# A change to a kernel

A Trainium2 kernel in Tile. Each change is traced through the code before it is run; then its result is given, and at the end why.

## The inputs

From the reference program:

~~~python
D_MODEL = 1024
BATCH = 1
SEQ = 256
DEPTH = 1
ATT_HEADS = 8
ATT_HEAD_DIM = D_MODEL // ATT_HEADS
ATT_WIDTH = ATT_HEADS * ATT_HEAD_DIM
MOBA_BLOCK = 256
MOBA_TOPK = 3
Q_CHUNK = 16
REL_BUCKETS = 32
REL_MAX_DIST = 128
ML_HEADS = 4
ML_HEAD_DIM = D_MODEL // ML_HEADS
ML_WIDTH = ML_HEADS * ML_HEAD_DIM
ML_CHUNK = 64
CONV_WIDTH = 4
EPS = 1e-6
NEG_INF = -1e30
SPLIT = [ATT_WIDTH] * 4 + [ML_WIDTH] * 5 + [ML_HEADS, ML_HEADS] + [D_MODEL, D_MODEL]
D_IN = sum(SPLIT)
SPLIT_IDX = tuple(int(i) for i in np.cumsum(SPLIT)[:-1])
kernel_name = 'moba_mlstm_gated_hybrid'
_drawn_inputs = setup_inputs
def setup_inputs(seed: int = 0) -> dict:
    key = jax.random.key(seed)
    ks = jax.random.split(key, 18)
    f32 = jnp.float32
    def nrm(k, shape, s):
        return jax.random.normal(k, shape, f32) * s
    D = D_MODEL
    return {
        'x': nrm(ks[0], (BATCH, SEQ, D), 1.0),
        'c': nrm(ks[1], (BATCH, D), 1.0),
        'w_ada': nrm(ks[2], (DEPTH, D, 3 * D), 0.5 * D ** -0.5),
        'b_ada': nrm(ks[3], (DEPTH, 3 * D), 0.02),
        'norm_w': 1.0 + nrm(ks[4], (DEPTH, D), 0.02),
        'w_in': nrm(ks[5], (DEPTH, D, D_IN), D ** -0.5),
        'q_norm_w': 1.0 + nrm(ks[6], (DEPTH, ATT_HEAD_DIM), 0.02),
        'k_norm_w': 1.0 + nrm(ks[7], (DEPTH, ATT_HEAD_DIM), 0.02),
        'rel_bias': nrm(ks[8], (REL_BUCKETS, ATT_HEADS), 0.5),
        'conv_w': nrm(ks[9], (DEPTH, CONV_WIDTH, 2 * ML_WIDTH), CONV_WIDTH ** -0.5),
        'conv_b': nrm(ks[10], (DEPTH, 2 * ML_WIDTH), 0.02),
        'b_igate': nrm(ks[11], (DEPTH, ML_HEADS), 0.1),
        'b_fgate': jnp.linspace(3.0, 6.0, ML_HEADS, dtype=f32)[None, :] + nrm(ks[12], (DEPTH, ML_HEADS), 0.1),
        'ml_norm_w': 1.0 + nrm(ks[13], (DEPTH, ML_WIDTH), 0.02),
        'w_att_proj': nrm(ks[14], (DEPTH, ATT_WIDTH, D), ATT_WIDTH ** -0.5),
        'w_ml_proj': nrm(ks[15], (DEPTH, ML_WIDTH, D), ML_WIDTH ** -0.5),
        'w_out': nrm(ks[16], (DEPTH, D, D), D ** -0.5),
    }
def setup_inputs(seed=0):
    import zlib
    import numpy as np
    out = dict(_drawn_inputs(seed))
    spreads = {}
    factors = {'b_ada': 3.751,
     'norm_w': 8.0,
     'q_norm_w': 8.0,
     'k_norm_w': 8.0,
     'rel_bias': 2.821,
     'conv_b': 8.0,
     'b_igate': 8.0,
     'ml_norm_w': 8.0}
    for name, (base, spread) in spreads.items():
        noise = np.random.default_rng([zlib.crc32(name.encode()), seed]).standard_normal(out[name].shape)
        drawn = base * np.exp(spread * noise) if base else spread * noise
        out[name] = __import__('jax').numpy.asarray(drawn.astype(out[name].dtype))
    for name, factor in factors.items():
        out[name] = (out[name] * factor).astype(out[name].dtype)
    return out
~~~

## The kernel

This version passes the check below.

~~~python
import math
from contextlib import ExitStack
import concourse.bass as bass
import concourse.tile as tile
from concourse import mybir
from concourse._compat import with_exitstack
from concourse.masks import make_identity
F32 = mybir.dt.float32
F32R = mybir.dt.float32r
AF = mybir.ActivationFunctionType
OP = mybir.AluOpType
AX = mybir.AxisListType
D = 1024
S = 256
KT = 8
AH, AD = 8, 128
MH, MD = 4, 256
EPS = 1e-6
NEG = -1e30
BUCKETS = 32
COL = dict(qa=0, ka=1024, va=2048, za=3072, qm=4096, km=5120, vm=6144, zm=7168, om=8192,
           ig=9216, fg=9220, ga=9224, gm=10248)
D_IN = 11272
P_NW, P_SH, P_SC, P_CB, P_ML, P_QN, P_KN, P_CW, P_C, P_G, NPRM = 0, 8, 16, 24, 40, 48, 49, 50, 114, 122, 123
P1_LOADS = "A0 A1 W0 A2 W1 A3 W2 A4 W3 A5 W4 A6 W5 A7 W6 W7".split()
P1_STEPS = ("C0 O0 H0 L2 C1 W0 O1 H1 M0 L2 C2 W1 O2 H2 M1 L2 C3 W2 O3 H3 M2 L2 S0 C4 W3 O4 H4 M3 L2 C5 W4 O5 H5 M4 "
            "L2 C6 W5 O6 H6 M5 L2 C7 W6 O7 H7 M6 W7 M7").split()
def rel_bucket_starts():
    first, ratio = BUCKETS // 2, math.log(128 / (BUCKETS // 2))
    out = []
    for dist in range(S):
        if dist < first:
            out.append(dist)
        else:
            out.append(min(first + int(math.log(dist / first) / ratio * (BUCKETS - first) + 1e-9),
                           BUCKETS - 1))
    return out
@with_exitstack
def tile_hybrid(ctx: ExitStack, tc: tile.TileContext, x, params, rel_t, w_gates, ada_mod, ada_gate,
                b_gate, w_in, w_att_proj, w_ml_proj, w_out, out):
    nc = tc.nc
    PS = bass.MemoryType.PSUM
    x2 = x.rearrange("o (t p) d -> p (o t) d", p=128)
    o2 = out.rearrange("o (t p) d -> p (o t) d", p=128)
    win = w_in.rearrange("o (k p) n -> p (o k) n", p=128)
    watt = w_att_proj.rearrange("o (k p) n -> p (o k) n", p=128)
    wml = w_ml_proj.rearrange("o (k p) n -> p (o k) n", p=128)
    wout = w_out.rearrange("o (k p) n -> p (o k) n", p=128)
    consts = ctx.enter_context(tc.tile_pool(name="consts", bufs=1))
    rawp = ctx.enter_context(tc.tile_pool(name="rawp", bufs=6))
    dram = ctx.enter_context(tc.tile_pool(name="dram", bufs=1, space=bass.MemoryType.DRAM))
    ctx.enter_context(tc.manual_schedule())
    ident = consts.tile([128, 128], F32, name="ident")
    ones = consts.tile([128, 128], F32, name="ones")
    prm = consts.tile([128, NPRM], F32, name="prm")
    relT = consts.tile([AH, BUCKETS], F32, name="relT")
    rvec = consts.tile([AH, 384], F32, name="rvec")
    gw = consts.tile([128, KT, 36], F32, name="gw")
    gwh = consts.tile([128, KT, 36], F32R, name="gwh")
    gwl = consts.tile([128, KT, 36], F32R, name="gwl")
    gateb = consts.tile([128, D], F32, name="gateb")
    hTh = consts.tile([128, KT, S], F32R, name="hTh")
    hTl = consts.tile([128, KT, S], F32R, name="hTl")
    Ab = consts.tile([128, KT], F32, name="Ab")
    Bb = consts.tile([128, KT], F32, name="Bb")
    b1 = consts.tile([128, KT], F32, name="b1")
    mhalf = consts.tile([128, 16], F32, name="mhalf")
    qns = consts.tile([128, 1], F32, name="qns")
    ssx = consts.tile([128, 2], F32, name="ssx")
    rsx = consts.tile([128, 2], F32, name="rsx")
    rvd = dram.tile([32, AH, 384], F32, name="rvd")
    cp = prm[:, P_C:P_C + KT]
    bgt = prm[:36, P_G:P_G + 1]
    p1 = ExitStack()
    ph = p1.enter_context(tc.tile_pool(name="ph1", bufs=1, reuse_waits="tile"))
    pp = p1.enter_context(tc.tile_pool(name="ps1", bufs=1, space=PS))
    xt = ph.tile([128, 2, D], F32, name="xt")
    xnT = ph.tile([128, KT, S], F32, name="xnT")
    for t in range(2):
        nc.sync.dma_start(xt[:, t], x2[:, t])
    nc.scalar.dma_start(prm, params)
    make_identity(nc, ident)
    nc.vector.memset(ones, 1.0)
    nc.vector.memset(mhalf, -0.5)
    nc.gpsimd.memset(rvec, NEG)
    adat, acc, wrow, wsp = {}, {}, {}, {}
    def load_ada(k):
        t = ph.tile([128, KT, 2, 128], F32, name="adat", bufs=3)
        for j in range(0, KT, 4):
            nc.sync.dma_start(t[:, j:j + 4], ada_mod[k, :, j:j + 4])
        adat[k] = t
    def load_row(k):
        t = rawp.tile([128, 2048], F32, name="raw")
        nc.sync.dma_start(t[:, :1536], win[:, k, 0:1536])
        wrow[k] = t
    def chain(k):
        t = adat[k]
        a = ph.tile([128, 2, 128], F32, name="acc", bufs=2)
        nc.vector.tensor_scalar(a, t[:, 0], cp[:, 0:1], None, op0=OP.mult)
        for j in range(1, KT):
            nc.vector.scalar_tensor_tensor(a, t[:, j], cp[:, j:j + 1], a, op0=OP.mult, op1=OP.add)
        acc[k] = a
    def colsum(k):
        pc = pp.tile([128, 2, 1], F32, name="aux1", bufs=2)
        for s in range(2):
            nc.tensor.matmul(pc[:, s], acc[k][:, s], ones[:, 0:1], start=True, stop=True)
        acc[k] = pc
    def modulate(k):
        pc = acc[k]
        kc = slice(k, k + 1)
        nc.scalar.activation(Ab[:, kc], pc[:, 1], AF.Identity, scale=prm[:, P_NW + k:P_NW + k + 1], bias=b1[:, kc])
        nc.scalar.activation(Bb[:, kc], pc[:, 0], AF.Identity, bias=prm[:, P_SH + k:P_SH + k + 1])
        hf = ph.tile([128, S], F32, name="hf", bufs=2)
        nc.scalar.activation(hTh[:, k], xnT[:, k], AF.Identity, scale=Ab[:, kc], bias=Bb[:, kc])
        nc.gpsimd.tensor_scalar(hf, xnT[:, k], Ab[:, kc], Bb[:, kc], op0=OP.mult, op1=OP.add)
        nc.gpsimd.tensor_tensor(hTl[:, k], hf, hTh[:, k].bitcast(F32), op=OP.subtract)
    def split_row(k):
        h = ph.tile([128, 1536], F32R, name="wrh", bufs=3)
        l = ph.tile([128, 1536], F32R, name="wrl", bufs=3)
        w = wrow[k]
        nc.scalar.copy(h[:, :512], w[:, :512])
        nc.scalar.copy(h[:, 512:], w[:, 512:1536])
        for c0, e in ((0, nc.vector), (512, nc.gpsimd), (1024, nc.gpsimd)):
            cs = slice(c0, c0 + 512)
            e.tensor_tensor(l[:, cs], w[:, cs], h[:, cs].bitcast(F32), op=OP.subtract)
        wsp[k] = (h, l)
    pm = [pp.tile([128, 2, 512], F32, name=f"pm{i}") for i in range(3)]
    def mm_row(k):
        h, l = wsp[k]
        for ch in range(3):
            cs = slice(ch * 512, (ch + 1) * 512)
            for t in range(2):
                a, b = hTh[:, k, t * 128:(t + 1) * 128], hTl[:, k, t * 128:(t + 1) * 128]
                o = pm[ch][:, t]
                nc.tensor.matmul(o, a, h[:, cs], start=k == 0, stop=False)
                nc.tensor.matmul(o, a, l[:, cs], start=False, stop=False)
                nc.tensor.matmul(o, b, h[:, cs], start=False, stop=k == KT - 1)
    lp = [0]
    def next_loads(n):
        while n and lp[0] < len(P1_LOADS):
            (load_ada if P1_LOADS[lp[0]][0] == "A" else load_row)(int(P1_LOADS[lp[0]][1]))
            lp[0] += 1
            n -= 1
    next_loads(4)
    sq = ph.tile([128, D], F32, name="sq")
    for t in range(2):
        nc.scalar.activation(sq, xt[:, t], AF.Square, accum_out=ssx[:, t:t + 1])
        nc.gpsimd.tensor_scalar(rsx[:, t:t + 1], ssx[:, t:t + 1], 1.0 / D, EPS, op0=OP.mult, op1=OP.add)
        nc.gpsimd.tensor_tensor(rsx[:, t:t + 1], rsx[:, t:t + 1], mhalf[:, 0:1], op=OP.pow)
    nc.vector.scalar_tensor_tensor(b1, prm[:, P_SC:P_SC + 8], 1.0, prm[:, P_NW:P_NW + 8], op0=OP.add, op1=OP.mult)
    nc.vector.tensor_scalar(qns, prm[:, P_QN:P_QN + 1], AD ** -0.5, None, op0=OP.mult)
    nc.vector.tensor_scalar(xt[:, 0], xt[:, 0], rsx[:, 0:1], None, op0=OP.mult)
    nc.scalar.activation(xt[:, 1], xt[:, 1], AF.Copy, scale=rsx[:, 1:2])
    for kp in range(4):
        pa = pp.tile([128, 2, 256], F32, name="aux1", bufs=2)
        for kk in range(2):
            for t in range(2):
                k = 2 * kp + kk
                nc.tensor.transpose(pa[:, kk, t * 128:(t + 1) * 128], xt[:, t, k * 128:(k + 1) * 128], ident)
        nc.scalar.copy(xnT[:, 2 * kp:2 * kp + 2, :], pa)
    nc.scalar.dma_start(gw, w_gates.rearrange("(k p) n -> p k n", p=128))
    nc.scalar.dma_start(relT, rel_t)
    def small_prep():
        bk = rel_bucket_starts()
        for b in range(BUCKETS):
            ds_ = [d for d in range(S) if bk[d] == b]
            m0, m1 = 255 - max(ds_), 255 - min(ds_) + 1
            nc.gpsimd.tensor_copy(rvec[:, m0:m1], relT[:, b:b + 1].to_broadcast([AH, m1 - m0]))
        nc.gpsimd.dma_start(rvd.rearrange("b h m -> h b m"), rvec[:, None, :].to_broadcast([AH, 32, 384]))
        nc.scalar.copy(gwh, gw)
        nc.vector.tensor_tensor(gwl, gw, gwh.bitcast(F32), op=OP.subtract)
    for step in P1_STEPS:
        op, k = step[0], int(step[1])
        if op == "L":
            next_loads(k)
        elif op == "S":
            small_prep()
        else:
            dict(C=chain, O=colsum, H=modulate, W=split_row, M=mm_row)[op](k)
    chunks = []
    def seg(kind, src, c0, name, stat=None):
        for hf in range(2):
            chunks.append(dict(kind=kind, src=src, c0=c0, half=hf, name=name, stat=stat))
    chunks.append(dict(kind="tok", src=win, c0=COL["ka"], half=1, name="ka", stat=None))
    seg("tok", win, COL["va"], "va")
    seg("ws", win, COL["za"], "za")
    seg("ws", win, COL["qm"], "qm")
    seg("ws", win, COL["km"], "km")
    seg("ws", watt, 0, "att", "ya")
    seg("tok", win, COL["zm"], "zm")
    seg("tok", win, COL["vm"], "vm")
    seg("tok", win, COL["om"], "om")
    seg("ws", win, COL["ga"], "ga")
    seg("ws", win, COL["gm"], "gm")
    seg("ws", wml, 0, "ml", "ym")
    seg("tok", wout, 0, "out", "y")
    NCH = len(chunks)
    NG = 4 * NCH
    C = {}
    for i, ch in enumerate(chunks):
        C[ch["name"], ch["half"]] = i
    def done(name, half):
        return 4 * (C[name, half] + 1)
    loads = []
    raw_of = {}
    last_use = {}
    def add_load(fn):
        loads.append(fn)
        return len(loads) - 1
    def raw_tile():
        return rawp.tile([128, 2048], F32, name="raw")
    rawt = {}
    def mk_single(q):
        def f():
            t = raw_tile()
            v = t.rearrange("p (k n) -> p k n", k=4)
            nc.sync.dma_start(v, win[:, 4 * q:4 * q + 4, COL["ka"] + 512:COL["ka"] + 1024])
            return v
        return f
    def mk_pair(src, c0, kp):
        def f():
            t = raw_tile()
            v = t.rearrange("p (k n) -> p k n", k=2)
            nc.sync.dma_start(v, src[:, 2 * kp:2 * kp + 2, c0:c0 + 1024])
            return v
        return f
    GSEG = ("att", "zm", "vm", "om")
    gate_loads = []
    for i, ch in enumerate(chunks):
        if i == 0:
            for q in range(2):
                li = add_load(mk_single(q))
                for g in (2 * q, 2 * q + 1):
                    raw_of[g] = (li, slice(2 * (g % 2), 2 * (g % 2) + 2), slice(0, 512))
                last_use[li] = 2 * q + 1
        elif ch["half"] == 0:
            if ch["name"] in GSEG:
                gate_loads.append(add_load(mk_pair(ada_gate, 0, len(gate_loads))))
            for kp in range(4):
                li = add_load(mk_pair(ch["src"], ch["c0"], kp))
                for hf in range(2):
                    raw_of[4 * (i + hf) + kp] = (li, slice(0, 2), slice(hf * 512, hf * 512 + 512))
                last_use[li] = 4 * (i + 1) + kp
    xload = add_load(lambda: None)
    issued = [0]
    def issue(n):
        while issued[0] < min(n, len(loads) - 1):
            rawt[issued[0]] = loads[issued[0]]()
            issued[0] += 1
    issue(6)
    p1.close()
    hl = ctx.enter_context(tc.tile_pool(name="hl", bufs=1, reuse_waits="tile"))
    ps = ctx.enter_context(tc.tile_pool(name="ps", bufs=1, space=PS, reuse_waits="tile"))
    SL = {}
    def slot(tag, shape, dt, name):
        return hl.tile(shape, dt, name=name, tag=tag, bufs=1)
    def aux(shape):
        return ps.tile(shape, F32, name="aux", bufs=4)
    whl = {}
    HB = 5
    pool_lo = set()
    for nm in ("qm", "km"):
        for hf in range(2):
            pool_lo.update((done(nm, hf) + 3, done(nm, hf) + 4))
    def split(g):
        li, ks, cs = raw_of[g]
        w = rawt[li][:, ks, cs]
        h = hl.tile([128, 2, 512], F32R, name="wh", bufs=HB)
        l = hl.tile([128, 2, 512], F32R, name="wl", bufs=HB)
        nc.scalar.copy(h, w)
        e = nc.gpsimd if g in pool_lo else nc.vector
        e.tensor_tensor(l, w, h.bitcast(F32), op=OP.subtract)
        whl[g] = (h, l)
    hooks = {}
    def at(step, fn, *a):
        hooks.setdefault(step, []).append((fn, a))
    T = {}
    def qk_evac(ps_t, which, half):
        if which + "t" not in T:
            T[which + "t"] = slot("s0" if which == "q" else "s1", [128, 2, 2, 512], F32, which + "t")
            T[which + "T"] = slot("s2" if which == "q" else "s3", [128, AH, S], F32, which + "T")
        tok = T[which + "t"][:, half]
        nc.scalar.copy(tok, ps_t)
        sqt = hl.tile([128, 2, 512], F32, name="sqt", tag="scr", bufs=2)
        nc.scalar.activation(sqt, ps_t, AF.Square)
        ms = hl.tile([128, 8], F32, name="ms", bufs=4)
        nc.vector.tensor_reduce(ms, sqt.rearrange("p t (h d) -> p (t h) d", d=AD), axis=AX.X, op=OP.add)
        nc.gpsimd.tensor_scalar(ms, ms, 1.0 / AD, EPS, op0=OP.mult, op1=OP.add)
        nc.gpsimd.tensor_tensor(ms, ms, mhalf[:, 0:8], op=OP.pow)
        T["ms", which, half] = ms
    def qk_norm(which, half):
        v = T[which + "t"][:, half].rearrange("p t (h d) -> p (t h) d", d=AD)
        nc.vector.tensor_tensor(v, v, T["ms", which, half].unsqueeze(2).to_broadcast([128, 8, AD]), op=OP.mult)
    def qk_T(which, half):
        tok, dst = T[which + "t"], T[which + "T"]
        sc = qns if which == "q" else prm[:, P_KN:P_KN + 1]
        for h0 in (4 * half, 4 * half + 2):
            pa = aux([128, 2, 256])
            for hh in range(2):
                for t in range(2):
                    nc.tensor.transpose(pa[:, hh, t * 128:(t + 1) * 128],
                                        tok[:, half, t, (h0 % 4 + hh) * 128:(h0 % 4 + hh + 1) * 128], ident)
            nc.vector.tensor_scalar(dst[:, h0:h0 + 2, :], pa, sc, None, op0=OP.mult)
    def bias_read():
        L = 384
        Tb = slot("bias", [128, AH, S], F32, "Tb")
        for a in range(4):
            src = bass.AP(tensor=rvd.tensor, offset=rvd.offset + 127 - 32 * a,
                          ap=[[AH * L - 1, 32], [L, AH], [1, S]])
            nc.sync.dma_start(Tb[32 * a:32 * a + 32], src)
        T["Tb"] = Tb
    def gates_mm():
        pg = aux([36, S])
        for k in range(KT):
            nc.tensor.matmul(pg, gwh[:, k], hTh[:, k], start=k == 0, stop=False)
            nc.tensor.matmul(pg, gwl[:, k], hTh[:, k], start=False, stop=False)
            nc.tensor.matmul(pg, gwh[:, k], hTl[:, k], start=False, stop=k == KT - 1)
        T["pg"] = pg
    f = slice(32, 36)
    def gates_1():
        pg = T["pg"]
        G = slot("s6", [36, 8, S], F32, "G")
        T["G"] = G
        nc.vector.tensor_scalar(G[f, 0], pg[f], bgt[f], None, op0=OP.add)
        nc.vector.tensor_scalar(G[0:4, 0], pg[0:4], bgt[0:4], None, op0=OP.add)
        nc.vector.memset(G[0:4, 2], 0.0)
        nc.scalar.activation(G[f, 1], G[f, 0], AF.Abs)
        nc.scalar.activation(G[f, 1], G[f, 1], AF.Exp, scale=-1.0)
    def gates_2():
        G = T["G"]
        nc.vector.tensor_scalar(G[f, 2], G[f, 1], 1.0, None, op0=OP.add)
        nc.scalar.activation(G[f, 3], G[f, 2], AF.Ln)
        nc.vector.scalar_tensor_tensor(G[f, 4], G[f, 2], -1.0, G[f, 1], op0=OP.add, op1=OP.subtract)
        nc.vector.reciprocal(G[f, 2], G[f, 2])
    def gates_3():
        G = T["G"]
        nc.vector.tensor_tensor(G[f, 4], G[f, 4], G[f, 2], op=OP.mult)
        nc.vector.tensor_tensor(G[f, 3], G[f, 3], G[f, 4], op=OP.subtract)
        nc.vector.scalar_tensor_tensor(G[f, 5], G[f, 0], 0.0, G[f, 3], op0=OP.min, op1=OP.subtract)
        nc.vector.tensor_copy(G[0:4, 1], G[f, 5])
    def gates_4():
        G = T["G"]
        nc.vector.tensor_tensor_scan(G[0:4, 3], G[0:4, 1], G[0:4, 2], 0.0, op0=OP.add, op1=OP.add)
        GE = hl.tile([36, S], F32, name="GE")
        T["GE"] = GE
        nc.gpsimd.memset(GE, 0.0)
        nc.vector.tensor_tensor(GE[0:4], G[0:4, 0], G[0:4, 3], op=OP.subtract)
        nc.vector.tensor_tensor_scan(G[0:4, 4], GE[0:4], GE[0:4], 0.0, op0=OP.max, op1=OP.max)
    def gates_5():
        G = T["G"]
        nc.vector.tensor_scalar(G[0:4, 5], G[0:4, 4], -1.0, None, op0=OP.mult)
        nc.vector.tensor_tensor(G[0:4, 6], G[0:4, 3], G[0:4, 4], op=OP.add)
        nc.scalar.activation(T["GE"][32:36], G[0:4, 6], AF.Exp, scale=-1.0)
        T["md"] = dram.tile([4, S], F32, name="md")
        nc.sync.dma_start(T["md"], G[0:4, 5])
    def gates_6():
        NM = hl.tile([128, MH, 384], F32, name="NM")
        T["NM"] = NM
        md = T["md"]
        nc.sync.dma_start(NM[:, :, 0:S], bass.AP(tensor=md.tensor, offset=md.offset,
                                                 ap=[[0, 128], [S, MH], [1, S]]))
    def gates_7():
        NM = T["NM"]
        nc.gpsimd.tensor_copy(NM[:, :, 256:384], NM[:, :, 128:256])
        for c0 in (0, 256):
            nc.gpsimd.affine_select(NM[:, :, c0:c0 + 128], NM[:, :, c0:c0 + 128], pattern=[[0, MH], [1, 128]],
                                    compare_op=OP.is_ge, fill=NEG, base=0, channel_multiplier=-1)
    def gates_T():
        pa = aux([128, 2, 64])
        for t in range(2):
            nc.tensor.transpose(pa[:, t, 0:36], T["GE"][:, t * 128:(t + 1) * 128], ident[:36, :36])
        gc = hl.tile([128, 2, 36], F32, name="gc")
        nc.vector.tensor_copy(gc, pa[:, :, 0:36])
        T["gc"] = gc
    def gates_D():
        DT = T["NM"]
        for h in range(MH):
            nc.scalar.activation(DT[:, h, 0:256], DT[:, h, 0:256], AF.Exp, bias=T["gc"][:, 0, h:h + 1])
            nc.scalar.activation(DT[:, h, 256:384], DT[:, h, 256:384], AF.Exp, bias=T["gc"][:, 1, h:h + 1])
    def att_qk(h):
        qT, kT, Tb = T["qT"], T["kT"], T["Tb"]
        if "PT" not in T:
            T["PT"] = slot("s5", [128, AH, 384], F32, "PT")
        s_ps = aux([128, 384])
        nc.tensor.matmul(s_ps[:, 0:256], qT[:, h, 128:256], kT[:, h, :], start=True, stop=True)
        nc.tensor.matmul(s_ps[:, 256:384], qT[:, h, 0:128], kT[:, h, 0:128], start=True, stop=True)
        P = hl.tile([128, 384], F32, name="P", bufs=3)
        st = hl.tile([128, 4], F32, name="st", bufs=3)
        nc.vector.tensor_tensor_reduce(P[:, 0:256], s_ps[:, 0:256], Tb[:, h, :], -1.0, 3e38, OP.add, OP.min,
                                       st[:, 0:1])
        nc.vector.tensor_tensor_reduce(P[:, 256:384], s_ps[:, 256:384], Tb[:, h, 128:256], -1.0, 3e38, OP.add,
                                       OP.min, st[:, 1:2])
        nc.scalar.activation(P[:, 0:256], P[:, 0:256], AF.Exp, scale=-1.0, bias=st[:, 0:1], accum_out=st[:, 2:3])
        nc.scalar.activation(P[:, 256:384], P[:, 256:384], AF.Exp, scale=-1.0, bias=st[:, 1:2],
                             accum_out=st[:, 3:4])
        nc.vector.reciprocal(st[:, 2:4], st[:, 2:4])
        nc.vector.tensor_scalar(P[:, 0:256], P[:, 0:256], st[:, 2:3], None, op0=OP.mult)
        nc.vector.tensor_scalar(P[:, 256:384], P[:, 256:384], st[:, 3:4], None, op0=OP.mult)
        T["P", h] = P
    def att_PT(h):
        P = T["P", h]
        pa = aux([128, 384])
        nc.tensor.transpose(pa[:, 0:128], P[:, 256:384], ident)
        nc.tensor.transpose(pa[:, 128:256], P[:, 0:128], ident)
        nc.tensor.transpose(pa[:, 256:384], P[:, 128:256], ident)
        nc.scalar.copy(T["PT"][:, h], pa)
    def att_av(h0):
        va, PT, sza = T["va"], T["PT"], T["za"]
        if "yah" not in T:
            T["yah"] = slot("s1", [128, AH, S], F32R, "yah")
            T["yal"] = slot("s2", [128, AH, S], F32R, "yal")
        pa = aux([128, 2, 256])
        for hh in range(2):
            h = h0 + hh
            nc.tensor.matmul(pa[:, hh, :], va[:, 0, h * 128:(h + 1) * 128], PT[:, h, 0:256], start=hh == 0,
                             stop=False, skip_group_check=True)
            nc.tensor.matmul(pa[:, hh, 128:256], va[:, 1, h * 128:(h + 1) * 128], PT[:, h, 256:384], start=False,
                             stop=hh == 1, skip_group_check=True)
        yf = hl.tile([128, 2, 256], F32, name="yf", tag="scr", bufs=2)
        hs = slice(h0, h0 + 2)
        nc.vector.tensor_tensor(yf, pa, sza[:, hs], op=OP.mult)
        nc.scalar.copy(T["yah"][:, hs], yf)
        nc.gpsimd.tensor_tensor(T["yal"][:, hs], yf, T["yah"][:, hs].bitcast(F32), op=OP.subtract)
    def ev_va(pt, half):
        if half == 0:
            T["va"] = slot("s4", [128, 2, D], F32, "vat")
        nc.scalar.copy(T["va"][:, :, half * 512:half * 512 + 512], pt)
    def ev_za(pt, half):
        if half == 0:
            T["za"] = slot("s0", [128, AH, S], F32, "zat")
        nc.scalar.activation(T["za"][:, 4 * half:4 * half + 4], pt, AF.Silu)
    def conv(pt, half, nm, q):
        if nm not in T:
            T[nm] = slot("s3" if nm == "qm" else "s0", [128, KT, S], F32, nm + "T")
        base = (0 if nm == "qm" else 8) + 4 * half
        ii = (2 * q, 2 * q + 1)
        def col(r):
            return prm[:, r:r + 1]
        for i in ii:
            nc.scalar.activation(T[nm][:, 4 * half + i], pt[:, i], AF.Identity, scale=col(P_CW + 48 + base + i),
                                 bias=col(P_CB + base + i))
        for j in (2, 1, 0):
            sh = 3 - j
            for i in ii:
                d = T[nm][:, 4 * half + i, sh:]
                nc.vector.scalar_tensor_tensor(d, pt[:, i, :S - sh], col(P_CW + 16 * j + base + i), d,
                                               op0=OP.mult, op1=OP.add)
    def conv_silu(half, nm, q):
        d = T[nm][:, 4 * half + 2 * q:4 * half + 2 * q + 2]
        nc.scalar.activation(d, d, AF.Silu)
    def ev_att(pt, half):
        if half == 0:
            T["att"] = slot("s4", [128, KT, S], F32, "attT")
        nc.scalar.copy(T["att"][:, 4 * half:4 * half + 4], pt)
    def ev_zm(pt, half):
        if half == 0:
            T["zm"] = slot("s1", [128, 2, D], F32, "zmt")
        nc.scalar.activation(T["zm"][:, :, half * 512:half * 512 + 512], pt, AF.Silu)
    def ev_vm(pt, half):
        if half == 0:
            T["vm"] = slot("s0", [128, 2, MH, MD + 1], F32, "vaug")
            nc.gpsimd.memset(T["vm"][:, :, :, MD:MD + 1], 1.0)
        nc.scalar.copy(T["vm"][:, :, 2 * half:2 * half + 2, 0:MD], pt.rearrange("p t (h d) -> p t h d", d=MD))
    def ev_om(pt, half):
        if half == 0:
            T["om"] = slot("s2", [128, 2, D], F32, "omt")
        nc.scalar.activation(T["om"][:, :, half * 512:half * 512 + 512], pt, AF.Sigmoid)
    def ev_ga(pt, half):
        if half == 0:
            T["ga"] = slot("s5", [128, KT, S], F32, "gat")
        v = T["ga"][:, 4 * half:4 * half + 4]
        nc.scalar.activation(v, pt, AF.Sigmoid)
        nc.gpsimd.tensor_tensor(v, v, T["att"][:, 4 * half:4 * half + 4], op=OP.mult)
    def ev_gm(pt, half):
        if half == 0:
            T["gm"] = slot("s1", [128, KT, S], F32, "gmt")
        nc.scalar.activation(T["gm"][:, 4 * half:4 * half + 4], pt, AF.Sigmoid)
    def ev_ml(pt, half):
        if half == 0:
            T["yh"] = slot("s2", [128, KT, S], F32R, "yh")
            T["yl"] = slot("s6", [128, KT, S], F32R, "yl")
        for q in range(2):
            ks = slice(4 * half + 2 * q, 4 * half + 2 * q + 2)
            yf = hl.tile([128, 2, 256], F32, name="yf", tag="scr", bufs=2)
            nc.vector.tensor_tensor(yf, pt[:, 2 * q:2 * q + 2], T["gm"][:, ks], op=OP.mult)
            nc.vector.tensor_tensor(yf, yf, T["ga"][:, ks], op=OP.add)
            nc.scalar.copy(T["yh"][:, ks], yf)
            nc.vector.tensor_tensor(T["yl"][:, ks], yf, T["yh"][:, ks].bitcast(F32), op=OP.subtract)
    def ml_scores(h):
        qm, km = T["qm"], T["km"]
        pa = aux([128, 384])
        for kt in range(2):
            ct = 2 * h + kt
            nc.tensor.matmul(pa[:, 0:256], km[:, ct, 0:128], qm[:, ct, :], start=kt == 0, stop=kt == 1)
        for kt in range(2):
            ct = 2 * h + kt
            nc.tensor.matmul(pa[:, 256:384], km[:, ct, 128:256], qm[:, ct, 128:256], start=kt == 0, stop=kt == 1)
        nc.vector.scalar_tensor_tensor(T["NM"][:, h], pa, MD ** -0.5, T["NM"][:, h], op0=OP.mult, op1=OP.mult)
    def ml_num(h):
        SD, vm, so = T["NM"], T["vm"], T["om"]
        if "den" not in T:
            T["den"] = hl.tile([128, 2, MH], F32, name="den")
            T["ssq"] = hl.tile([128, 2, MH], F32, name="ssq")
        for t in range(2):
            pa = aux([128, MD + 1])
            nc.tensor.matmul(pa, SD[:, h, t * 128:(t + 1) * 128], vm[:, 0, h, :], start=True, stop=t == 0)
            if t:
                nc.tensor.matmul(pa, SD[:, h, 256:384], vm[:, 1, h, :], start=False, stop=True)
            u = so[:, t, h * MD:(h + 1) * MD]
            nc.vector.tensor_tensor(u, pa[:, 0:MD], u, op=OP.mult)
            nc.scalar.activation(T["den"][:, t, h:h + 1], pa[:, MD:MD + 1], AF.Abs)
            sqm = hl.tile([128, MD], F32, name="sqm", bufs=2)
            nc.scalar.activation(sqm, u, AF.Square, accum_out=T["ssq"][:, t, h:h + 1])
    def ml_y(hp):
        hs = slice(2 * hp, 2 * hp + 2)
        so, sz = T["om"], T["zm"]
        em = T["gc"][:, :, 32 + 2 * hp:34 + 2 * hp]
        r = hl.tile([128, 2, 2], F32, name="r", bufs=2)
        f = hl.tile([128, 2, 2], F32, name="f", bufs=2)
        nc.vector.tensor_tensor(r, T["den"][:, :, hs], em, op=OP.max)
        nc.vector.reciprocal(r, r)
        nc.vector.tensor_tensor(f, T["ssq"][:, :, hs], r, op=OP.mult)
        nc.vector.tensor_tensor(f, f, r, op=OP.mult)
        nc.gpsimd.tensor_scalar(f, f, 1.0 / MD, EPS, op0=OP.mult, op1=OP.add)
        nc.gpsimd.tensor_tensor(f, f, mhalf[:, 0:4].rearrange("p (a b) -> p a b", a=2), op=OP.pow)
        nc.gpsimd.tensor_tensor(f, f, r, op=OP.mult)
        for t in range(2):
            for hh in range(2):
                h = 2 * hp + hh
                u = so[:, t, h * MD:(h + 1) * MD]
                nc.vector.scalar_tensor_tensor(u, u, f[:, t, hh:hh + 1], sz[:, t, h * MD:(h + 1) * MD],
                                               op0=OP.mult, op1=OP.mult)
    def ml_T(kp):
        if kp == 0:
            T["ymh"] = slot("s0", [128, KT, S], F32R, "ymh")
            T["yml"] = slot("s3", [128, KT, S], F32R, "yml")
        pa = aux([128, 2, 256])
        for kk in range(2):
            for t in range(2):
                k = 2 * kp + kk
                nc.tensor.transpose(pa[:, kk, t * 128:(t + 1) * 128], T["om"][:, t, k * 128:(k + 1) * 128], ident)
        for kk in range(2):
            k = 2 * kp + kk
            wcol = prm[:, P_ML + k:P_ML + k + 1]
            nc.scalar.activation(T["ymh"][:, k], pa[:, kk], AF.Copy, scale=wcol)
            nc.vector.scalar_tensor_tensor(T["yml"][:, k], pa[:, kk], wcol, T["ymh"][:, k].bitcast(F32),
                                           op0=OP.mult, op1=OP.subtract)
    def gate_init():
        ga = slot("bias", [128, D], F32, "gacc")
        T["gacc"] = ga
        nc.gpsimd.memset(ga, 0.0)
        nc.scalar.dma_start(ga[0:1, :], b_gate)
    def gate_acc(j):
        ga, w = T["gacc"], rawt[gate_loads[j // 2]]
        nc.vector.scalar_tensor_tensor(ga, w[:, j % 2], cp[:, j:j + 1], ga, op0=OP.mult, op1=OP.add)
    def gate_bc():
        for n in range(2):
            pa = aux([128, 512])
            nc.tensor.matmul(pa, ones, T["gacc"][:, n * 512:(n + 1) * 512], start=True, stop=True)
            nc.scalar.copy(gateb[:, n * 512:(n + 1) * 512], pa)
    def load_x():
        t = raw_tile()
        T["x"] = t.rearrange("p (t d) -> p t d", t=2)
        nc.sync.dma_start(T["x"], x2)
    def ev_out(pt, half, t):
        cs = slice(half * 512, half * 512 + 512)
        o = hl.tile([128, 512], F32, name="o", tag="scr", bufs=2)
        nc.vector.tensor_tensor(o, pt[:, t], gateb[:, cs], op=OP.mult)
        nc.vector.tensor_tensor(o, o, T["x"][:, t, cs], op=OP.add)
        nc.sync.dma_start(o2[:, t, cs], o)
    EV = dict(va=ev_va, za=ev_za, att=ev_att,
              zm=ev_zm, vm=ev_vm, om=ev_om, ga=ev_ga, gm=ev_gm, ml=ev_ml)
    at(0, qk_evac, pm[0], "q", 0)
    at(0, qk_evac, pm[1], "q", 1)
    at(0, qk_evac, pm[2], "k", 0)
    at(0, bias_read)
    at(0, qk_norm, "q", 0)
    at(0, qk_norm, "q", 1)
    at(0, qk_norm, "k", 0)
    at(1, gates_1)
    at(2, qk_T, "q", 0)
    at(2, gates_2)
    at(3, qk_T, "q", 1)
    at(3, gates_3)
    at(4, qk_T, "k", 0)
    at(4, gates_4)
    at(5, qk_norm, "k", 1)
    at(5, gates_5)
    at(7, qk_T, "k", 1)
    at(8, gates_6)
    at(10, gates_T)
    at(11, gates_7)
    at(12, gates_D)
    for h in range(AH):
        at(6 + h, att_qk, h)
        at(8 + h, att_PT, h)
    for nm in ("qm", "km"):
        for hf in range(2):
            s = done(nm, hf)
            for q in range(2):
                at(s + q, lambda i, *a: conv(mmt[i], *a), C[nm, hf], hf, nm, q)
                at(s + q + 1, conv_silu, hf, nm, q)
    for q in range(2):
        at(done("za", 0) + 1 + q, att_av, 2 * q)
        at(done("za", 1) + 1 + q, att_av, 4 + 2 * q)
    s = done("km", 0)
    at(s + 3, ml_scores, 0)
    at(s + 4, ml_scores, 1)
    s = done("km", 1)
    at(s + 3, ml_scores, 2)
    at(s + 4, ml_scores, 3)
    at(4 * C["att", 0] - 10, gate_init)
    gate_left = {}
    for q, nm in enumerate(GSEG):
        s = 4 * C[nm, 0] - 4
        at(s, gate_acc, 2 * q)
        at(s + 1, gate_acc, 2 * q + 1)
        gate_left[s + 1] = gate_loads[q]
    at(4 * C["ga", 0], gate_bc)
    for hp in range(2):
        s = done("om", hp)
        at(s + 1, ml_num, 2 * hp)
        at(s + 2, ml_num, 2 * hp + 1)
        at(s + 3, ml_y, hp)
        at(s + 6, ml_T, 2 * hp)
        at(s + 7, ml_T, 2 * hp + 1)
    A = HB - 1
    cons = {}
    for li, g in last_use.items():
        cons.setdefault(g, []).append(li)
    consumed = set()
    mmt = {}
    def pump():
        n = 0
        while n in consumed:
            n += 1
        issue(n + 6)
    gates_mm()
    stat = dict(ya=("yah", "yal"), ym=("ymh", "yml"), y=("yh", "yl"))
    for g in range(A):
        split(g)
        consumed.update(li for li in cons.get(g, []) if li not in gate_loads)
    pump()
    for g in range(NG):
        ci, kp = divmod(g, 4)
        ch = chunks[ci]
        if g + A < NG:
            split(g + A)
            consumed.update(li for li in cons.get(g + A, []) if li not in gate_loads)
        if kp == 0:
            if ci > 0:
                pc = chunks[ci - 1]
                if pc["name"] == "ka":
                    qk_evac(mmt[ci - 1], "k", 1)
                elif pc["name"] in EV:
                    EV[pc["name"]](mmt[ci - 1], pc["half"])
                elif pc["name"] == "out":
                    for t in range(2):
                        ev_out(mmt[ci - 1], pc["half"], t)
            sh = [128, 2, 512] if ch["kind"] == "tok" else [128, 4, 256]
            mmt[ci] = ps.tile(sh, F32, name="mm", bufs=2)
        for fn, a in hooks.get(g, []):
            fn(*a)
        if g in gate_left:
            consumed.add(gate_left[g])
        pump()
        if g == NG - 8:
            load_x()
        sh_, sl_ = (hTh, hTl) if ch["stat"] is None else (T[stat[ch["stat"]][0]], T[stat[ch["stat"]][1]])
        wh, wl = whl[g]
        if ci == NCH - 1:
            continue
        for kk in range(2):
            k = 2 * kp + kk
            first, last = k == 0, k == KT - 1
            if ch["kind"] == "tok":
                for t in range(2):
                    a, b = sh_[:, k, t * 128:(t + 1) * 128], sl_[:, k, t * 128:(t + 1) * 128]
                    nc.tensor.matmul(mmt[ci][:, t], a, wh[:, kk], start=first, stop=False)
                    nc.tensor.matmul(mmt[ci][:, t], a, wl[:, kk], start=False, stop=False)
                    nc.tensor.matmul(mmt[ci][:, t], b, wh[:, kk], start=False, stop=last)
            else:
                for i in range(4):
                    cs = slice(i * 128, (i + 1) * 128)
                    o = mmt[ci][:, i]
                    nc.tensor.matmul(o, wh[:, kk, cs], sh_[:, k], start=first and i % 2 == 0, stop=False,
                                     skip_group_check=True)
                    nc.tensor.matmul(o, wh[:, kk, cs], sl_[:, k], start=False, stop=False, skip_group_check=True)
                    nc.tensor.matmul(o, wl[:, kk, cs], sh_[:, k], start=False, stop=last and i % 2 == 1,
                                     skip_group_check=True)
    ci = NCH - 1
    for t in range(2):
        for k in range(KT):
            wh, wl = whl[4 * ci + k // 2]
            a, b = T["yh"][:, k, t * 128:(t + 1) * 128], T["yl"][:, k, t * 128:(t + 1) * 128]
            nc.tensor.matmul(mmt[ci][:, t], a, wh[:, k % 2], start=k == 0, stop=False)
            nc.tensor.matmul(mmt[ci][:, t], a, wl[:, k % 2], start=False, stop=False)
            nc.tensor.matmul(mmt[ci][:, t], b, wh[:, k % 2], start=False, stop=k == KT - 1)
        ev_out(mmt[ci], 1, t)
_OUTS = [((1, 256, 1024), 'float32')]
def _lay_out(x, c, w_ada, b_ada, norm_w, w_in, q_norm_w, k_norm_w, rel_bias, conv_w, conv_b, b_igate, b_fgate,
             ml_norm_w, w_att_proj, w_ml_proj, w_out):
    import numpy as np
    params = np.zeros((128, NPRM), x.dtype)
    for col, a in ((P_NW, norm_w), (P_SH, b_ada[:, :2 * D]), (P_CB, conv_b), (P_ML, ml_norm_w), (P_QN, q_norm_w),
                   (P_KN, k_norm_w), (P_CW, conv_w)):
        a = a.reshape(-1, 128).T
        params[:, col:col + a.shape[1]] = a
    params[:, P_C:P_C + KT] = c.reshape(128, KT)
    params[0:4, P_G] = b_igate[0]
    params[32:36, P_G] = b_fgate[0]
    w_gates = np.zeros((D, 36), x.dtype)
    w_gates[:, 0:4] = w_in[0, :, COL["ig"]:COL["ig"] + 4]
    w_gates[:, 32:36] = w_in[0, :, COL["fg"]:COL["fg"] + 4]
    ada_mod = w_ada[0, :, :2 * D].reshape(128, KT, 2, KT, 128).transpose(3, 0, 1, 2, 4)
    ada_gate = w_ada[0, :, 2 * D:].reshape(128, KT, D)
    return dict(x=x, params=params, rel_t=rel_bias.T, w_gates=w_gates, ada_mod=ada_mod, ada_gate=ada_gate,
                b_gate=b_ada[:, 2 * D:], w_in=w_in, w_att_proj=w_att_proj, w_ml_proj=w_ml_proj, w_out=w_out)
def kernel(**inputs):
    import numpy as _np
    import concourse.bacc as _bacc
    import concourse.tile as _tile
    from concourse import mybir as _mybir
    from concourse.bass_utils import run_bass_kernel_spmd as _run
    nc = _bacc.Bacc("TRN2", target_bir_lowering=False, num_devices=1)
    arrays, args = {}, []
    for name, a in _lay_out(**{k: _np.asarray(v) for k, v in inputs.items()}).items():
        a = _np.ascontiguousarray(a)
        arrays[f"in_{name}_dram"] = a
        args.append(nc.dram_tensor(f"in_{name}_dram", a.shape, _mybir.dt.from_np(a.dtype), kind="ExternalInput").ap())
    for i, (shape, dtype) in enumerate(_OUTS):
        dt = _mybir.dt.from_np(_np.dtype(dtype))
        args.append(nc.dram_tensor(f"out_{i}_dram", shape, dt, kind="ExternalOutput").ap())
    with _tile.TileContext(nc) as tc:
        tile_hybrid(tc, *args)
    r = _run(nc, [arrays], core_ids=[0])
    return r.results[0]["out_0_dram"]
~~~

## The check

Each version is built for the chip and then run in the instruction-level simulator with its race detector on. The run must end, and the outputs must be finite and agree with the reference within bounds. A version can fail by a data race, a semaphore race, a deadlock, NaN or inf, wrong values, a read of memory that it has not written, or a refusal by the build. The simulator fills memory that was never written with NaN and refuses most reads of bytes that still belong to an earlier tile. Tile gives a tile its slot at its first write; tiles of one tag take their slots in the order in which the code first writes them, while other ready work may be reordered; a deadlock over slots is found when the kernel is built.

## Change 1, to the kernel above

~~~diff
--- before.py
+++ after.py
@@ -23,8 +23,8 @@
 D_IN = 11272
 P_NW, P_SH, P_SC, P_CB, P_ML, P_QN, P_KN, P_CW, P_C, P_G, NPRM = 0, 8, 16, 24, 40, 48, 49, 50, 114, 122, 123
 P1_LOADS = "A0 A1 W0 A2 W1 A3 W2 A4 W3 A5 W4 A6 W5 A7 W6 W7".split()
-P1_STEPS = ("C0 O0 H0 L2 C1 W0 O1 H1 M0 L2 C2 W1 O2 H2 M1 L2 C3 W2 O3 H3 M2 L2 S0 C4 W3 O4 H4 M3 L2 C5 W4 O5 H5 M4 "
-            "L2 C6 W5 O6 H6 M5 L2 C7 W6 O7 H7 M6 W7 M7").split()
+P1_STEPS = ("C0 O0 H0 L2 C1 W0 O1 H1 M0 L2 C2 W1 O2 H2 M1 L2 C3 W2 O3 H3 M2 L2 C4 W3 O4 H4 M3 L2 C5 W4 O5 H5 M4 "
+            "L2 C6 W5 O6 H6 M5 L2 C7 W6 O7 H7 M6 W7 S0 M7").split()
 def rel_bucket_starts():
     first, ratio = BUCKETS // 2, math.log(128 / (BUCKETS // 2))
     out = []
@@ -79,6 +79,7 @@
     for t in range(2):
         nc.sync.dma_start(xt[:, t], x2[:, t])
     nc.scalar.dma_start(prm, params)
+    nc.scalar.dma_start(relT, rel_t)
     make_identity(nc, ident)
     nc.vector.memset(ones, 1.0)
     nc.vector.memset(mhalf, -0.5)
@@ -124,7 +125,6 @@
             cs = slice(c0, c0 + 512)
             e.tensor_tensor(l[:, cs], w[:, cs], h[:, cs].bitcast(F32), op=OP.subtract)
         wsp[k] = (h, l)
-    pm = [pp.tile([128, 2, 512], F32, name=f"pm{i}") for i in range(3)]
     def mm_row(k):
         h, l = wsp[k]
         for ch in range(3):
@@ -158,23 +158,25 @@
                 k = 2 * kp + kk
                 nc.tensor.transpose(pa[:, kk, t * 128:(t + 1) * 128], xt[:, t, k * 128:(k + 1) * 128], ident)
         nc.scalar.copy(xnT[:, 2 * kp:2 * kp + 2, :], pa)
+    pm = [pp.tile([128, 2, 512], F32, name=f"pm{i}") for i in range(3)]
     nc.scalar.dma_start(gw, w_gates.rearrange("(k p) n -> p k n", p=128))
-    nc.scalar.dma_start(relT, rel_t)
-    def small_prep():
+    def rel_prep():
         bk = rel_bucket_starts()
         for b in range(BUCKETS):
             ds_ = [d for d in range(S) if bk[d] == b]
             m0, m1 = 255 - max(ds_), 255 - min(ds_) + 1
             nc.gpsimd.tensor_copy(rvec[:, m0:m1], relT[:, b:b + 1].to_broadcast([AH, m1 - m0]))
         nc.gpsimd.dma_start(rvd.rearrange("b h m -> h b m"), rvec[:, None, :].to_broadcast([AH, 32, 384]))
+    def gw_prep():
         nc.scalar.copy(gwh, gw)
         nc.vector.tensor_tensor(gwl, gw, gwh.bitcast(F32), op=OP.subtract)
+    rel_prep()
     for step in P1_STEPS:
         op, k = step[0], int(step[1])
         if op == "L":
             next_loads(k)
         elif op == "S":
-            small_prep()
+            gw_prep()
         else:
             dict(C=chain, O=colsum, H=modulate, W=split_row, M=mm_row)[op](k)
     chunks = []
@@ -281,8 +283,9 @@
             T[which + "T"] = slot("s2" if which == "q" else "s3", [128, AH, S], F32, which + "T")
         tok = T[which + "t"][:, half]
         nc.scalar.copy(tok, ps_t)
+    def qk_ms(which, half):
         sqt = hl.tile([128, 2, 512], F32, name="sqt", tag="scr", bufs=2)
-        nc.scalar.activation(sqt, ps_t, AF.Square)
+        nc.scalar.activation(sqt, T[which + "t"][:, half], AF.Square)
         ms = hl.tile([128, 8], F32, name="ms", bufs=4)
         nc.vector.tensor_reduce(ms, sqt.rearrange("p t (h d) -> p (t h) d", d=AD), axis=AX.X, op=OP.add)
         nc.gpsimd.tensor_scalar(ms, ms, 1.0 / AD, EPS, op0=OP.mult, op1=OP.add)
@@ -300,7 +303,7 @@
                 for t in range(2):
                     nc.tensor.transpose(pa[:, hh, t * 128:(t + 1) * 128],
                                         tok[:, half, t, (h0 % 4 + hh) * 128:(h0 % 4 + hh + 1) * 128], ident)
-            nc.vector.tensor_scalar(dst[:, h0:h0 + 2, :], pa, sc, None, op0=OP.mult)
+                nc.scalar.activation(dst[:, h0:h0 + 2, :], pa, AF.Copy, scale=sc)
     def bias_read():
         L = 384
         Tb = slot("bias", [128, AH, S], F32, "Tb")
@@ -321,23 +324,25 @@
         pg = T["pg"]
         G = slot("s6", [36, 8, S], F32, "G")
         T["G"] = G
-        nc.vector.tensor_scalar(G[f, 0], pg[f], bgt[f], None, op0=OP.add)
-        nc.vector.tensor_scalar(G[0:4, 0], pg[0:4], bgt[0:4], None, op0=OP.add)
-        nc.vector.memset(G[0:4, 2], 0.0)
+        nc.scalar.activation(G[f, 0], pg[f], AF.Identity, bias=bgt[f])
+        nc.scalar.activation(G[0:4, 0], pg[0:4], AF.Identity, bias=bgt[0:4])
         nc.scalar.activation(G[f, 1], G[f, 0], AF.Abs)
         nc.scalar.activation(G[f, 1], G[f, 1], AF.Exp, scale=-1.0)
+        nc.gpsimd.memset(G[0:4, 2], 0.0)
+        nc.gpsimd.tensor_scalar(G[f, 2], G[f, 1], 1.0, None, op0=OP.add)
+        nc.gpsimd.tensor_scalar(G[f, 4], G[f, 2], -1.0, None, op0=OP.add)
+        nc.gpsimd.tensor_tensor(G[f, 4], G[f, 4], G[f, 1], op=OP.subtract)
+        nc.gpsimd.tensor_scalar(G[f, 5], G[f, 0], 0.0, None, op0=OP.min)
     def gates_2():
         G = T["G"]
-        nc.vector.tensor_scalar(G[f, 2], G[f, 1], 1.0, None, op0=OP.add)
         nc.scalar.activation(G[f, 3], G[f, 2], AF.Ln)
-        nc.vector.scalar_tensor_tensor(G[f, 4], G[f, 2], -1.0, G[f, 1], op0=OP.add, op1=OP.subtract)
-        nc.vector.reciprocal(G[f, 2], G[f, 2])
     def gates_3():
         G = T["G"]
-        nc.vector.tensor_tensor(G[f, 4], G[f, 4], G[f, 2], op=OP.mult)
-        nc.vector.tensor_tensor(G[f, 3], G[f, 3], G[f, 4], op=OP.subtract)
-        nc.vector.scalar_tensor_tensor(G[f, 5], G[f, 0], 0.0, G[f, 3], op0=OP.min, op1=OP.subtract)
-        nc.vector.tensor_copy(G[0:4, 1], G[f, 5])
+        nc.vector.reciprocal(G[f, 2], G[f, 2])
+        nc.gpsimd.tensor_tensor(G[f, 4], G[f, 4], G[f, 2], op=OP.mult)
+        nc.gpsimd.tensor_tensor(G[f, 3], G[f, 3], G[f, 4], op=OP.subtract)
+        nc.gpsimd.tensor_tensor(G[f, 5], G[f, 5], G[f, 3], op=OP.subtract)
+        nc.scalar.copy(G[0:4, 1], G[f, 5])
     def gates_4():
         G = T["G"]
         nc.vector.tensor_tensor_scan(G[0:4, 3], G[0:4, 1], G[0:4, 2], 0.0, op0=OP.add, op1=OP.add)
@@ -570,27 +575,28 @@
         nc.sync.dma_start(o2[:, t, cs], o)
     EV = dict(va=ev_va, za=ev_za, att=ev_att,
               zm=ev_zm, vm=ev_vm, om=ev_om, ga=ev_ga, gm=ev_gm, ml=ev_ml)
+    at(0, qk_evac, pm[1], "q", 1)
     at(0, qk_evac, pm[0], "q", 0)
-    at(0, qk_evac, pm[1], "q", 1)
     at(0, qk_evac, pm[2], "k", 0)
+    for a in (("q", 0), ("k", 0), ("q", 1)):
+        at(0, qk_ms, *a)
+    for a in (("q", 0), ("k", 0), ("q", 1)):
+        at(0, qk_norm, *a)
     at(0, bias_read)
-    at(0, qk_norm, "q", 0)
-    at(0, qk_norm, "q", 1)
-    at(0, qk_norm, "k", 0)
-    at(1, gates_1)
     at(2, qk_T, "q", 0)
-    at(2, gates_2)
-    at(3, qk_T, "q", 1)
-    at(3, gates_3)
-    at(4, qk_T, "k", 0)
-    at(4, gates_4)
+    at(3, qk_T, "k", 0)
+    at(4, qk_T, "q", 1)
     at(5, qk_norm, "k", 1)
-    at(5, gates_5)
     at(7, qk_T, "k", 1)
-    at(8, gates_6)
-    at(10, gates_T)
-    at(11, gates_7)
-    at(12, gates_D)
+    at(3, gates_1)
+    at(4, gates_2)
+    at(9, gates_3)
+    at(11, gates_4)
+    at(12, gates_5)
+    at(14, gates_6)
+    at(14, gates_T)
+    at(15, gates_7)
+    at(16, gates_D)
     for h in range(AH):
         at(6 + h, att_qk, h)
         at(8 + h, att_PT, h)
@@ -652,6 +658,7 @@
                 pc = chunks[ci - 1]
                 if pc["name"] == "ka":
                     qk_evac(mmt[ci - 1], "k", 1)
+                    qk_ms("k", 1)
                 elif pc["name"] in EV:
                     EV[pc["name"]](mmt[ci - 1], pc["half"])
                 elif pc["name"] == "out":
~~~

### Trace

1. The hunks, in the diff's order.
- `P1_STEPS`: `S0` moves from before `C4` to between `W7` and `M7`.
- `relT` load moves up beside the `prm` load on the scalar queue.
- `pm`, three PSUM tiles of 4 KiB, is created after the `xnT` transposes.
- `small_prep` splits into `rel_prep`, called before the steps, and `gw_prep`, called at `S0`.
- `qk_evac` loses the squaring; `qk_ms` reads the SBUF copy `T[which + "t"]`.
- `qk_T`: the evacuation goes from VectorE to a ScalarE `AF.Copy` with `scale=sc`, and its indentation changes.
- `gates_1` to `gates_3`: operations move to ScalarE and GpSimd; tile `G`, tag `s6`.
- Hooks: new order at step 0, new steps for the gates, `k` half 0 before `q` half 1.
- After chunk `ka`, `qk_ms("k", 1)` follows `qk_evac`.

2. Does `gw_prep` still precede its readers? `gwh` and `gwl` are read in `gates_mm`, after every step of `P1_STEPS`. `S0` now comes one step before the last, and the `gw` DMA is issued before the loop. The writes `nc.scalar.copy(gwh, gw)` and the `gwl` subtraction precede the matmuls, and Tile draws those edges. Closed.

3. Does `rel_prep` read written bytes? `rvec` gets its `memset` on GpSimd, and `relT` is filled by the moved DMA; both are traced before `rel_prep()`. The 32 copies cover positions 0 to 255, and 256 to 383 keep `NEG`. The `rvd` write is traced before `bias_read` at step 0. These edges order the DMAs through DRAM.

4. Do the moved `pm` tiles change space? Tags `pm0` to `pm2` take two banks each, six in all; `aux1` takes two single-bank slots. The sum is 8 banks, the same tags as before. `mm_row` reads the name `pm` only when called in the step loop, after its assignment. No fault here.

5. Does `qk_ms` have its source? The three `qk_evac` calls write halves q1, q0 and k0 into `qt` and `kt`; only then do the three `qk_ms` calls run. `scr` has two slots of `[128,2,512]`; the first `sqt` is read by its own reduction before the third takes a slot. `ms` has four slots; q0, k0, q1 and later k1 fill them. `qk_norm` follows all three at step 0. The `k` half 1 pair runs at g=4, before `qk_norm("k", 1)` at step 5. Good.

6. `qk_T` next, with its nesting. The tile is made by `pa = aux([128, 2, 256])` in the `h0` loop. Inside `for hh in range(2)`, `for t in range(2)` writes `pa[:, hh, t * 128:(t + 1) * 128]`. The removed evacuation stood at the depth of `for hh`, after both trips. The added line `nc.scalar.activation(dst[:, h0:h0 + 2, :], pa, AF.Copy, scale=sc)` stands at the depth of `for t`, so it runs once per `hh`.
First trip, `qk_T("q", 0)` at g=2, h0=0, hh=0: the two transposes write `pa[:, 0, 0:128]` and `pa[:, 0, 128:256]`, bytes 0 to 1023 of the bank. The activation then reads all of `pa`, 512 fp32, bytes 0 to 2047. Bytes 1024 to 2047 are `pa[:, 1, :]`.

7. Has anything else written `pa[:, 1, :]`? The only writers of this tile are the transposes, and those for hh=1 come after the activation in the program. No `memset` exists. The tile is the second `aux` allocation, after `pg` of `[36, 256]`. Its bank was last used, if at all, by a tile of the closed `ps1` pool, so those bytes are an earlier tile's or unwritten ones. Could reordering put the hh=1 transposes first? They overwrite bytes that the activation reads, so the write-after-read edge keeps them behind it. The read therefore precedes the write on every schedule.
The second activation, at hh=1, rewrites `dst[:, 0:2]` with complete data, so final values would be right; the first read is still of bytes the tile does not own as written. The same happens for h0=2 and in every later `qk_T`.

8. Is the scalar operand legal? `sc` is `qns` or a `[128, 1]` column of `prm`; the Trainium skill states that ScalarE reads PSUM and takes scale as a per-partition pointer. The engine change itself is sound.

9. The gate arithmetic: `G[f, 0]` to `G[f, 5]` lie in SBUF, so GpSimd may touch them; `pg` in PSUM is read by ScalarE alone. `gates_1` writes G2 as 1+e, G4 as (G2-1)-e, and G5 as min(x,0). `gates_2` takes the log of G2; `gates_3` inverts G2 only after that log, multiplies, subtracts, and forms G5-G3. The result equals the old one. `G[0:4, 2]` is zeroed before the scan at step 11, and `G[0:4, 1]` is copied at step 9. `md` is written at 12 and read at 14, `gates_T` at 14 reads `GE`, and `gates_D` at 16 follows `gates_7` at 15. `ml_scores` first runs well after 16.

10. Could the later `gates_1` block an `aux` slot? `pg` is allocation 1, `q` half 0 takes 2 and 3, and at step 3 `qk_T("k", 0)`, registered before `gates_1`, takes 4 and 5. With four slots, allocation 5 would need `pg`'s slot under strict rotation, and `pg`'s last reader is behind it on ScalarE. Taken from a free pool, it uses the slot of allocation 2 or 3, whose evacuations come earlier. The printed lines do not show strict rotation, so a deadlock is only possible.

11. Weighing. The read at step 2 of the loop of the unwritten half of `pa` happens on every schedule. The slot cycle depends on an allocation policy not shown. The forecast is a refused or NaN-filled PSUM read in the first `qk_T`, ranked as a read of memory the tile never wrote, with deadlock second.

Verdict before the run: it reads memory that it has not written, or goes out of bounds (chance of passing: 4 in 100).

### Result

The version read memory that it had not written, or went out of bounds.

~~~text
RuntimeError: Attempt to read data for psum tensor aux_696 (id: 18) accessed memory that's potentially conflicting with
  - pm0_149 (line 161, id: 5)
~~~

## Trying a fix

Steps 6 and 7 found this fault: aux_696 is the `pa` of `qk_T`, and the conflicting bytes belong to pm0_149, one of the `pm` tiles. The added `nc.scalar.activation` stands inside `for hh`; it needs the depth of that `for`, after both halves are written.

~~~diff
--- before.py
+++ after.py
@@ -304,5 +304,5 @@
                     nc.tensor.transpose(pa[:, hh, t * 128:(t + 1) * 128],
                                         tok[:, half, t, (h0 % 4 + hh) * 128:(h0 % 4 + hh + 1) * 128], ident)
-                nc.scalar.activation(dst[:, h0:h0 + 2, :], pa, AF.Copy, scale=sc)
+            nc.scalar.activation(dst[:, h0:h0 + 2, :], pa, AF.Copy, scale=sc)
     def bias_read():
         L = 384
~~~

Four transposes now cover all 512 columns of `pa` before its only read, and the ScalarE evacuation stays. No tile is added, so the space totals and the order of the `aux` allocations are unchanged. The failing version reached a read, so its build found no slot deadlock, which makes the one feared in step 10 unlikely. What remains is a fault in the moved gate operations that this read hid; steps 9 and 5 found none. Chance of passing: 90 in 100.

The patched version passed the check.

The run confirms that the whole-tile read inside `for hh` was the fault and that no second fault lay behind it in this check; the patched version was not run on a chip. The patch cures the fault and gives up no part of the change, as the evacuation stays on ScalarE. The other hunks passed together, and none was tested alone.

## Why change 1 failed

The rule that decides the case is the checker's, stated in the check's text: most reads of bytes that still belong to an earlier tile are refused, and this one was. Before the change, the `nc.vector.tensor_scalar` evacuation stood at the depth of `for hh`, so both trips had filled `pa` before its one read.

On a chip (not run) the code points to the checker alone: the hh=1 activation rewrites the same `dst[:, h0:h0 + 2, :]` from a full tile on the same engine, and `att_qk`, the first reader, starts at step 6 for head 0, with Tile ordering these accesses. The cost would be a wasted activation.

The trace in hindsight. The forecast was right. Step 6 found the changed depth, and step 7 decided it: the hh=1 transposes follow the read, and no other line writes the second half. The message settles what step 7 left open about the bank: its bytes were an earlier tile's, from the closed `ps1` pool.

Step 10 left open whether the four `aux` slots rotate strictly. The failing version was built and reached a read in the simulator, so the feared deadlock was absent there already. The patched version keeps the same order, with `pg` first, `qk_T` at steps 2 and 3, and `gates_1` after `qk_T("k", 0)`, and it passes. The patched version changes only this one indentation, so its pass also bears out the hunks that steps 2 to 5, 8 and 9 had cleared, as far as this check sees.

To carry over. When a line that reads a whole tile is moved or rewritten, check its loop depth against the loops that fill the tile, in PSUM or in SBUF: inside the filling loop it also reads the parts that later trips have yet to write, and unless something else wrote them first, those bytes are unwritten or an earlier tile's.
